# A change to a kernel

A Trainium2 kernel in raw Bass. Each change is traced through the code before it is run; then its result is given, and at the end why.

## The inputs

From the reference program:

~~~python
D_MODEL = 1024
BATCH = 1
SEQ = 1024
DEPTH = 2
DEC_BATCH = 8
DEC_SEQ = 1
PAST_LEN = 4096
PAGE_SIZE = 128
HEAD_DIM = 64
ROT_DIM = HEAD_DIM // 4
ROPE_THETA = 500000.0
DILATED_GROUPS = ((128, 1), (512, 4), (2048, 16))
N_GROUPS_A = len(DILATED_GROUPS)
N_HEADS_A = D_MODEL // HEAD_DIM
N_HEADS_B = D_MODEL // HEAD_DIM
N_KV_HEADS_B = 2
GQA_B = N_HEADS_B // N_KV_HEADS_B
WINDOW_B = 128
BLOCK_B = 128
D_FF = 2816
CONV_W = 3
N_MIXERS = 2
N_LAYERS_A = (DEPTH + 1) // 2
N_LAYERS_B = DEPTH // 2
ALPHA = (2.0 * DEPTH) ** 0.25
BETA = (8.0 * DEPTH) ** -0.25
LN_EPS = 1e-5
NEG_INF = -1e30
SCALE = 1.0 / math.sqrt(HEAD_DIM)
kernel_name = "hybrid_dilated_swa_sink_convffn_step"
~~~

The reference program's inputs, by name, type and shape:

~~~text
x_prompt: float32 [1, 1024, 1024]
x_sample: float32 [8, 1, 1024]
cache_a1: float32 [1, 8, 2, 128, 16, 64]
cache_a2: float32 [1, 8, 2, 512, 16, 64]
cache_a3: float32 [1, 8, 2, 2048, 16, 64]
cache_b: float32 [1, 8, 2, 128, 2, 64]
state_ffn: float32 [2, 8, 2, 2816]
w_qkv_a: float32 [1, 1024, 9216]
w_o_a: float32 [1, 1024, 1024]
w_qkv_b: float32 [1, 1024, 1280]
b_qkv_b: float32 [1, 1280]
sinks_b: float32 [1, 16]
w_o_b: float32 [1, 1024, 1024]
b_o_b: float32 [1, 1024]
w_up: float32 [2, 1024, 5632]
conv_w: float32 [2, 3, 2816]
conv_b: float32 [2, 2816]
w_down: float32 [2, 2816, 1024]
ln_g: float32 [2, 2, 1024]
ln_b: float32 [2, 2, 1024]
~~~

## The kernel

This version passes the check below. Parts that the changes do not touch are left out, as marked.

~~~python
import math
from contextlib import ExitStack
import numpy as np
import concourse.bass as bass
from concourse import mybir
F32 = mybir.dt.float32
F32R = mybir.dt.float32r
ALU = mybir.AluOpType
ACT = mybir.ActivationFunctionType
AX_X = mybir.AxisListType.X
P = 128
D = 1024
SEQ = 1024
NS = 8
T = SEQ + NS
PAST = 4096
HD = 64
NH = D // HD
ROT = HD // 4
THETA = 500000.0
GROUPS = ((128, 1), (512, 4), (2048, 16))
NG = len(GROUPS)
DIL = [d for _, d in GROUPS]
NKV_B = 2
# ... lines 25 to 28 left out
SCALE = 1.0 / math.sqrt(HD)
BIG = 1e30
KT = D // P
PAIRS = NH // 2
QT = SEQ // P
# ... lines 34 to 36 left out
CW = 352
KEYS = 128
def f32(ap):
    return ap.bitcast(F32)
def need(eng, sem, count):
    if isinstance(count, int) and count <= 0:
        return
    eng.wait_ge(sem, count)
# ... lines 45 to 48 left out
def semaphore(nc, name, sems):
    sems.append(nc.alloc_semaphore(name))
# ... lines 51 to 83 left out
SUPER = QT // 2
# ... lines 85 to 95 left out
def mixer_a(nc, x_hi, x_lo, dram, s_roll):
    ctx = ExitStack()
    sems = []
    with ctx:
        def sb(name, shape, dt=F32):
            return ctx.enter_context(nc.sbuf_tensor("a_" + name, shape, dt))
        def ps(name):
            return ctx.enter_context(nc.psum_tensor("a_" + name, [P, 512], F32))
        def sem(name):
            return semaphore(nc, "a_" + name, sems)
        raw = sb("raw", [P, 2, KT, P])
        v = sb("v", [P, QT, P])
        vt = sb("vt", [P, T])
        cos = sb("cos", [P, T])
        sin = sb("sin", [P, T])
        mask = sb("mask", [P, 2 * P])
        mask3 = sb("mask3", [P, P])
        ident = sb("ident", [P, P])
        ev = sb("ev", [P, 2, CW])
        rot = sb("rot", [P, CW])
        qp = sb("qp", [P, 2, CW])
# ... lines 117 to 127 left out
        qs, ks = (sb(name, [P, NG, PAIRS, NS]) for name in ("qs", "ks"))
# ... lines 129 to 131 left out
        with ExitStack() as lent:
            def sb_lent(name, shape, dt=F32R):
                return lent.enter_context(nc.sbuf_tensor("a_" + name, shape, dt))
# ... lines 135 to 141 stand in the diff
        pv_bank = ps("pv")
        x_bank = ps("vT_factors")
        s_const, s_xhi, s_xlo, s_sel, s_zero = (sem(x) for x in ("const", "xhi", "xlo", "selr", "zero"))
        x_in = [sem(f"x_in{i}") for i in range(KT)]
        w_in = [sem("w_in0"), sem("w_in1")]
        s_whi, s_wlo, s_gemm, s_evac = (sem(x) for x in ("whi", "wlo", "gemm", "evac"))
        s_shuf, s_t1, s_t2, s_qp, s_kq = (sem(x) for x in ("shuf", "t1", "t2", "qp", "kq"))
        kq_out = [sem("kq_out0"), sem("kq_out1")]
        s_vout, s_vtr, s_vev = (sem(x) for x in ("vout", "vtr", "vev"))
        s_scores, s_masked, s_probs, s_ptr, s_pt, s_pv, s_oev = (
            sem(x) for x in ("scores", "masked", "probs", "ptr", "pt", "pv", "oev"))
# ... lines 153 to 197 stand in the diff
        def steps(body):
            for u in range(-SUPER, NU + 2):
                body(u, u // SUPER, u % SUPER)
        def attends(u):
            return 0 <= u < NU
        def projects(i):
            return i + 1 < NI
        def pair_group(i):
            return divmod(i, NG)
        def merged(i, s):
            q, g = pair_group(i)
            if not 0 <= i < NI or q == 0 or g == 0 or s < 2:
                return None
            return q, 4 * (g - 1) + 2 * (s - 2)
# ... lines 212 to 217 stand in the diff
        def send_stats(queue, q):
            need(queue, s_stcp, q)
            need(queue, s_f, q - 1)
            queue.dma_start(dram["st_scr"], stT[:, :]).then_inc(s_stout, 16)
        def fetch_stats(queue, q, arrived, *which):
            need(queue, s_stout, q * 16)
            for w in which:
                src = dram["st_scr"][w * 48:(w + 1) * 48, :].rearrange("(g h j) i -> g (h j i)", g=NG, h=2)
                queue.dma_start(sr[:, w, 0, :], src[0].rearrange("(r i) -> r i", i=P)).then_inc(arrived, 16)
                for h in range(2):
                    row = src[1, h * SEQ:(h + 1) * SEQ].rearrange("(c b j i) -> b j c i", c=4, b=2, i=32)
                    for b in range(2):
                        queue.dma_start(
                            sr[8 * h + 4 * b:8 * h + 4 * b + 4, w, 1, :].rearrange("j (c i) -> j c i", c=4),
                            row[b]).then_inc(arrived, 16)
# ... lines 233 to 235 left out
        def store_merged(queue, p, tiles=slice(0, QT)):
            cols = slice(tiles.start * P, tiles.stop * P)
# ... lines 238 to 242 left out
        def _(sp_e):
            def load_block(b):
                need(sp_e, s_wlo, b - 1)
                sp_e.dma_start(raw[:, b % 2], dram["w_a"][b].rearrange("p (k c) -> p k c", k=KT)).then_inc(w_in[b % 2], 16)
# ... lines 247 to 253 left out
            for dst, name in ((cos, "cos"), (sin, "sin"), (mask, "mask_a"), (mask3, "mask_c"), (ident, "ident")):
                sp_e.dma_start(dst[:, :], dram[name]).then_inc(s_const, 16)
            sp_e.dma_start(vt[0:HD, 0:QT * P], dram["sel"]).then_inc(s_const, 16)
            load_block(2)
            pieces = [piece for it in range(4) for piece in roll_pieces(dram, it)]
# ... lines 259 to 286 stand in the diff
                if r < 3:
                    need(sp_e, s_qp, 6 * i1 + r + 1)
                    sp_e.dma_start(dram["kT"][g1][q1 * P:(q1 + 1) * P, off:off + width], qp[:, r % 2, 0:width]
                                   ).then_inc(kq_out[r % 2], 16)
            def body(u, i, s):
                q, g = pair_group(i)
                if attends(u):
                    roll(u)
                    if s == 0:
                        need(sp_e, s_evac, 9 * (i + 1))
# ... lines 297 to 323 stand in the diff
            sp_e.dma_start(dram["o_scr"].rearrange("(m p) s -> p m s", p=P)[:, :, SEQ:T], ot).then_inc(s_oout, 16)
            sp_e.wait_ge(s_oout, 16 * (PAIRS + 2))
            sp_e.wait_ge(s_vout, 16 * NI)
            sp_e.wait_ge(kq_out[0], 32 * NI)
            sp_e.wait_ge(kq_out[1], 16 * NI)
        @block.scalar
        def _(act):
            def split_w(b):
                act.wait_ge(w_in[b % 2], 16 * (b // 2 + 1))
                need(act, s_gemm, 3 * (b - 1))
                act.copy(w_hi[:, b % 2], raw[:, b % 2]).then_inc(s_whi, 1)
            split_w(0)
            for i in range(KT):
                act.wait_ge(x_in[i], 16)
                act.copy(x_hi[:, i, :], o[:, (i % 6) // NG, i % NG, :]).then_inc(s_xhi, 1)
# ... lines 339 to 346 left out
            def weigh(q):
                need(act, s_dd, q)
                act.activation(mw[:, :, :], dd[:, :, :], ACT.Exp).then_inc(s_mw, 1)
            def exponentials(u):
                i, s = divmod(u, SUPER)
                q, g = pair_group(i)
                for j in range(2):
                    w0 = first_key(u, j)
                    for h in range(2):
                        c = g * 16 + h * 8 + 2 * s + j
                        need(act, s_masked, 4 * u + 2 * j + h + 1)
                        act.activation(sp[:, u % 2, j, h, w0:], sp[:, u % 2, j, h, w0:], ACT.Exp,
                                       bias=st[:, q % 2, c:c + 1], scale=-1.0,
                                       accum_out=st[:, q % 2, 48 + c:49 + c]).then_inc(s_probs, 1)
            def evacuate_o(u):
                i, s = divmod(u, SUPER)
                q, g = pair_group(i)
                need(act, s_pv, 2 * u + 2)
                if g == 0 and s == 0:
                    need(act, s_oout, 16 * (q - 1))
                src = pv_bank[:, 0:2 * P].rearrange("p (i q) -> p i q", i=2)
                act.copy(pair_tokens(o[:, q % 2, g, 0:SEQ], g, s), pair_shape(src, g)).then_inc(s_oev, 1)
            def turned_probs(u):
                need(act, s_pv, 2 * u)
                for j in range(2):
                    c0 = 2 * first_key(u, j)
                    need(act, s_ptr, 2 * u + j + 1)
                    act.copy(pt[:, j, c0:], pt_bank[j][:, c0:]).then_inc(s_pt, 1)
            def evacuate_v(u, i, s):
                need(act, s_vtr, 2 * i + s + 1)
                need(act, s_pv, 2 * (u - 1))
                act.copy(v[:, 4 * s:4 * s + 4, :].rearrange("p a b -> p (a b)"), x_bank[:, :]).then_inc(s_vev, 1)
# ... lines 379 to 409 left out
            def body(u, i, s):
# ... lines 411 to 427 left out
                if projects(i):
                    turned = TURNED_AT[s]
                    for k, c in enumerate(CHUNKS_AT[s]):
                        if s > 0 and k < len(turned):
                            class_turned(i + 1, turned[k])
# ... lines 433 to 448 stand in the diff
        def _(pool):
            def split_w(b):
                pool.wait_ge(s_whi, b + 1)
                pool.tensor_tensor(w_lo[:, b % 2], raw[:, b % 2], f32(w_hi[:, b % 2]), ALU.subtract).then_inc(s_wlo, 1)
            def turn(i1, r):
                g1, k = i1 % NG, 6 * i1 + r
                off, width = CHUNKS[r % 3]
                need(pool, s_evac, 9 * i1 + r + 1)
                need(pool, s_kq, k - 1)
                need(pool, kq_out[r % 2], (32, 16)[r % 2] * i1 + (0, 0, 16, 16, 32, 16)[r])
                pool.tensor_tensor(qp[:, r % 2, 0:width], ev[:, r % 2, 0:width], cos[:, off:off + width],
                                   ALU.mult).then_inc(s_t2, 1)
                need(pool, s_t1, k + 1)
# ... lines 462 to 504 stand in the diff
            pool.wait_ge(s_vout, 16 * NI)
            for g in range(NG):
                pool.dma_start(vs[:, g], dram["vT"][g].rearrange("(m p) s -> p m s", p=P)[:, :, SEQ:T]).then_inc(s_dvs, 16)
        @block.vector
        def _(dve):
# ... lines 510 to 513 left out
                                  ALU.subtract).then_inc(s_xlo, 1)
            dve.wait_ge(s_const, 16 * 6)
# ... lines 516 to 521 stand in the diff
            def plain(ap, g):
                return ap if g == 0 else ap.rearrange("r (i c) -> r i c", c=DIL[g])
            def step(q, idx, ins):
                ins.then_inc(s_dve, 1)
                need(dve, s_dve, q * 8 + (idx + 1 - 8))
            def differences(q):
                if q < PAIRS:
                    need(dve, s_srin, q * (16 * 14))
                else:
                    dve.wait_ge(s_lcp, 1)
# ... lines 532 to 537 left out
            def factors(q):
# ... lines 539 to 541 left out
                den = sr[:, 1]
# ... lines 543 to 554 left out
            def replicate_stats(w):
# ... lines 556 to 561 left out
                cols = st[:, (PAIRS - 1) % 2, 48 * w:48 * w + 48]
# ... lines 563 to 578 left out
            def mask_scores(u):
# ... lines 580 to 582 left out
                for j in range(2):
                    w0 = first_key(u, j)
                    for h in range(2):
# ... lines 586 to 588 left out
                        dve.tensor_tensor_reduce(out=sp[:, u % 2, j, h, w0:],
                                                 in0=s_bank[h][:, 2 * P * j + w0:2 * P * (j + 1)], in1=mk,
                                                 scale=1.0, scalar=3.0e38, op0=ALU.add, op1=ALU.min,
                                                 accum_out=st[:, q % 2, c:c + 1]).then_inc(s_masked, 1)
            def turn(i1, r):
# ... lines 594 to 599 left out
                dve.tensor_tensor(rot[:, 0:width], rot[:, 0:width], sin[:, off:off + width], ALU.mult).then_inc(s_t1, 1)
            def body(u, i, s):
                q, g = pair_group(i)
                i0, s0 = divmod(u - 1, SUPER)
                if merged(i0, s0):
# ... lines 605 to 612 stand in the diff
                if u == NU:
                    replicate_stats(0)
                if u == NU:
                    replicate_stats(1)
                if attends(u) and q > 0 and g == 1 and s < 2:
# ... lines 618 to 622 left out
            nd = [0]
            def ordered(ins):
# ... lines 625 to 639 stand in the diff
                ordered(dve.reciprocal(den[:, col], den[:, col]))
# ... lines 641 to 646 stand in the diff
                                                 None, ALU.mult)
                last.then_inc(s_dn, 1)
# ... lines 649 to 655 stand in the diff
                ordered(dve.tensor_tensor(ot2, ot2, pn[:, 2], ALU.add))
            def own_heads(half):
                if half == 0:
                    dve.wait_ge(s_ddiag, 16)
                dve.wait_ge(s_val, NG * (half + 1))
                for x in range(2):
                    cols = slice(512 * x, 512 * x + 512)
                    last = dve.tensor_tensor(om[half][:, cols], v_banks[half][x][:, :], diag[:, cols], ALU.mult)
# ... lines 664 to 675 stand in the diff
                    own_values()
                if j == 3:
# ... lines 678 to 680 left out
            dve.tensor_tensor(ot, pv_bank[:, 0:PAIRS * NS].rearrange("p (m s) -> p m s", m=PAIRS), ot2,
                              ALU.add).then_inc(s_dot, 1)
        @block.tensor
        def _(pe):
            def stats_transpose(q):
# ... lines 686 to 688 left out
                pe.transpose(x_bank[0:96, 0:P], st[:, (q - 1) % 2, :], ident[:, :]).then_inc(s_sttr, 1)
# ... lines 690 to 716 left out
            def scores(u):
# ... lines 718 to 723 left out
                for j in range(2):
                    t, w0 = 2 * s + j, first_key(u, j)
                    for h in range(2):
                        rows = slice(HD * h, HD * h + HD)
                        q_cols, k_cols = slice(t * P, (t + 1) * P), slice((t - 1) * P + w0, (t + 1) * P)
                        pe.matmul(s_bank[h][:, 2 * P * j + w0:2 * P * (j + 1)], kq[i % 2][rows, 1, q_cols],
                                  kq[i % 2][rows, 0, k_cols], start=True, stop=True).then_inc(s_scores, 1)
            def weigh_values(u):
                i, s = divmod(u, SUPER)
                need(pe, s_oev, u)
                if s in (0, 2):
                    need(pe, s_vev, 2 * i + 1 + s // 2)
                for j in range(2):
                    need(pe, s_pt, 2 * u + j + 1)
                    b0 = first_key(u, j) // P
                    for b in range(b0, 2):
                        kt = 2 * s + j - 1 + b
                        for h in range(2):
                            c, rows = (2 * b + h) * P, slice(HD * h, HD * h + HD)
# ... lines 743 to 779 left out
            def body(u, i, s):
                if attends(u):
                    scores(u)
                if u == NU + 1:
# ... lines 784 to 793 stand in the diff
                    stats_transpose(stats_due(i, s))
                if merged(i, s):
                    spread_factors(*merged(i, s))
# ... lines 797 to 862 stand in the diff
                pe.wait_ge(s_dom, half + 1)
                dst = pv_bank[:, 0:PAIRS * NS].rearrange("p (m s) -> p m s", s=NS)
                for m in range(PAIRS):
                    last = pe.matmul(dst[:, m, 4 * half:4 * half + 4], om[half][:, m * P:(m + 1) * P], sel_b,
                                     start=True, stop=True)
# ... lines 868 to 881 stand in the diff
            gather_heads(0)
            for j in (4, 5):
                spread_factors(PAIRS, j)
            value_four(4)
# ... lines 886 to 894 left out
RING = 3
# ... lines 896 to 915 left out
NORM.sort(key=lambda x: x[2])
# ... lines 917 to 939 left out
def trunk(nc, x_hi, x_lo, banks, ring, zb, dram, layer):
# ... lines 941 to 945 left out
    with ctx:
        def sb(name, shape, dt=F32):
            return ctx.enter_context(nc.sbuf_tensor(f"t{layer}_" + name, shape, dt))
        def sem(name):
            return semaphore(nc, f"t{layer}_" + name, sems)
# ... lines 951 to 954 left out
        raw, w_hi, w_lo = ring
# ... lines 956 to 968 left out
        bias = sb("bias", [P, KT])
# ... lines 970 to 975 left out
        s_wlo = [sem("wlo_pool"), sem("wlo_dve")]
# ... lines 977 to 1476 left out
def mixer_b(nc, x_hi, x_lo, banks, ring, zb, dram):
    ctx = ExitStack()
    sems = []
    with ctx:
        def sb(name, shape, dt=F32):
            return ctx.enter_context(nc.sbuf_tensor("b_" + name, shape, dt))
        def sem(name):
            return semaphore(nc, "b_" + name, sems)
        raw, w_hi, w_lo = ring
        views = mixer_b_constants(zb)
        cos, sin, mask, ident, nsink, bias = (views[name] for name in ("cos", "sin", "mask", "ident", "nsink", "bias"))
# ... lines 1488 to 1492 left out
        vt = sb("vt", [P, T])
# ... lines 1494 to 1496 left out
        qp = sb("qp", [P, 2, CW])
# ... lines 1498 to 1504 left out
        den = sb("den", [P, 3, 2, 2])
        rden = sb("rden", [P, 3, 2, 2])
        qbd = sb("d_qbd", [P, NS, NKV_B, 16])
        vb = raw[:, 2, :].rearrange("p (b f) -> p b f", b=NS)
        kown = sb("d_kown", [P, NKV_B, NS])
        vs = sb("d_vs", [P, NKV_B, NS])
        probs = sb("d_probs", [P, 2, KEYS + 1])
        diag = sb("d_diag", [P, P])
        sel_h = sb("d_sel_h", [P, P])
        own = sb("d_own", [P, PAIRS, 4])
        own_x = sb("d_own_x", [P, 2, PAIRS, 4])
        dn = sb("d_dn", [P, 2, PAIRS, 4])
        pn = sb("d_pn", [P, PAIRS, NS])
# ... lines 1518 to 1522 left out
        nmx, dden, dts, des = (dsm[:, k, :] for k in range(4))
        kd = raw[:, 0:2, :].rearrange("p v (b k) -> p v b k", b=NS)
        om, pts = (sb(name, [P, 2, P])[:, :, :] for name in ("d_om", "d_pts"))
        kc = KEYS + 1
        gb = banks[6:8]
        gemm_bank = gb[0]
        s_bank, pt_bank, v_bank = banks[0:2], banks[2:4], banks[4:6]
        pv_bank = v_bank[0]
        s_prep, s_vt = sem("prep"), sem("vt")
        w_in = [sem("w_in0"), sem("w_in1")]
        s_whi, s_wlo, s_gemm, s_evac = (sem(x) for x in ("whi", "wlo", "gemm", "evac"))
        s_shuf, s_t1, s_t2, s_qp, s_rhi, s_rlo = (sem(x) for x in ("shuf", "t1", "t2", "qp", "rhi", "rlo"))
        r_out = [sem("r_out0"), sem("r_out1")]
        s_vout, s_vtr, s_vev = (sem(x) for x in ("vout", "vtr", "vev"))
# ... lines 1537 to 1541 left out
         s_dfin, s_dot) = (sem("d_" + x) for x in ("con", "k", "vs", "z", "key", "min", "exp", "es", "step", "norm", "tr", "pts",
                                                   "dn", "val", "om", "fin", "ot"))
# ... lines 1544 to 1550 left out
        TURNS = [(K0, 0), (Q0, 0), (K0, 1), (Q0, 1), (K0, 2), (Q0, 2)] + [(b, ch) for b in range(K1, NBLK) for ch in range(3)]
        HELD = (0, 2, 1, 3)
# ... lines 1553 to 1839 left out
            def ordered(ins):
                nd[0] += 1
                ins.then_inc(s_dstep, 1)
                dve.wait_ge(s_dstep, nd[0])
            def smallest():
                dve.wait_ge(s_dcon, 16 * 6)
                dve.wait_ge(s_dkey, 1)
                scores = gemm_bank[:, 0:2 * kc].rearrange("p (h c) -> p h c", h=2)[:, :, 1:]
                dve.tensor_scalar(dts, sink[:, 0:1].broadcast_to((P, 2)), -1.0, None, ALU.mult)
                ordered(dve.tensor_reduce(nmx, scores, op=ALU.min, axis=AX_X))
                ordered(dve.tensor_tensor(nmx, nmx, dts, ALU.min))
                dve.tensor_tensor(dts, nmx, sink[:, 0:1].broadcast_to((P, 2)), ALU.add).then_inc(s_dmin, 1)
            def normalise():
                dve.wait_ge(s_dexp, 2)
                dve.wait_ge(s_des, 1)
                ordered(dve.tensor_tensor(dden, dden, des, ALU.add))
                ordered(dve.reciprocal(dden, dden))
                dve.wait_ge(s_dz, 2)
                for half in range(2):
                    last = dve.tensor_scalar(probs[:, half, :], probs[:, half, :], dden[:, half:half + 1], None, ALU.mult)
                last.then_inc(s_dnorm, 1)
                dve.wait_ge(s_dnorm, 1)
                for half in range(2):
                    last = dve.tensor_scalar(dn[:, half], own[:, :, :], probs[:, half, KEYS:kc], None, ALU.mult)
                last.then_inc(s_dn, 1)
# ... lines 1865 to 1977 left out
            def key_products():
                pe.wait_ge(s_rhi, 3 * (2 + PAIRS))
                pe.wait_ge(s_evac, len(TURNS))
                pe.wait_ge(s_dk, 16 * 4)
                for half in range(2):
                    for own_key in range(2):
                        for kv in range(NKV_B):
                            for j in range(4):
                                b, c0 = 4 * half + j, half * kc + KEYS * own_key
                                rhs = kown[:, kv, b:b + 1] if own_key else kd[:, kv, b, :]
                                last = pe.matmul(gemm_bank[32 * j:32 * j + 16, c0:c0 + (1 if own_key else KEYS)],
                                                 qbd[:, b, kv, :], rhs, start=(kv == 0), stop=(kv == NKV_B - 1),
                                                 tile_position=(0, 32 * j))
                last.then_inc(s_dkey, 1)
# ... lines 1992 to 2044 left out
    for g, rows in ((2, 8), (1, 1), (0, 1), (3, 1)):
        src, dst = (dram["cache_b"], dram["roll_b"]) if g == 3 else (dram[f"cache{g}"], dram[f"roll{g}"])
# ... lines 2047 to 2060 left out
def build(nc, dram):
# ... lines 2062 to 2065 left out
    banks = [nc.alloc_psum_tensor(f"bank{i}", [P, 512], F32) for i in range(8)]
    ring = [nc.alloc_sbuf_tensor(name, [P, RING, KT * P], dt) for name, dt in (("raw", F32), ("w_hi", F32R), ("w_lo", F32R))]
# ... lines 2068 to 2073 left out
    with nc.Block() as block:
        @block.sync
        def _(sp):
            sp.wait_ge(s_roll, 16 * ROLLS)
def shape_constants():
# ... lines 2079 to 2083 left out
    cos, sin = np.ones((P, T), f), np.zeros((P, T), f)
    half = ROT // 2
# ... lines 2086 to 2091 left out
    out = dict(
        cos=cos, sin=sin, ident=np.eye(P, dtype=f),
# ... lines 2094 to 2108 left out
    own = lambda want: ((b4[:, None, None] == seqs) & want & real[:, None, None]).astype(f)
# ... lines 2110 to 2121 left out
def lay_out(x_prompt, x_sample, cache_a1, cache_a2, cache_a3, cache_b, state_ffn, w_qkv_a, w_o_a, w_qkv_b,
            b_qkv_b, sinks_b, w_o_b, b_o_b, w_up, conv_w, conv_b, w_down, ln_g, ln_b):
    ins = shape_constants()
    ins["xT"] = np.concatenate([x_prompt[0], x_sample[:, 0]], 0).T
    w = w_qkv_a[0].reshape(KT, P, NG, 3, PAIRS, P)[:, :, :, [1, 0, 2]]
    ins["w_a"] = w.transpose(4, 2, 3, 1, 0, 5).reshape(PAIRS * NG * 3, P, D)
    for g, cache in enumerate((cache_a1, cache_a2, cache_a3)):
# ... lines 2129 to 2135 stand in the diff
    twice = lambda a, kv: np.concatenate([a[..., HD * kv:HD * kv + HD]] * 2, -1)
    ins["w_b"] = weight_blocks(np.concatenate([twice(wk, 0), twice(wk, 1), wv, wq], 1))
    ins["bias_b"] = feature_tiles(np.concatenate([twice(bk, 0), twice(bk, 1), bv, bq]))
    ins["sinks"] = sinks_b[0]
    ins["sink_rows"] = np.tile(np.pad(sinks_b[0], (0, 32 - NH)), 4)[:, None]
# ... lines 2141 to 2158 left out
def kernel(**inputs):
    import concourse.bacc as bacc
    from concourse.bass_utils import run_bass_kernel_spmd
    ins = lay_out(**{k: np.asarray(v) for k, v in inputs.items()})
    nc = bacc.Bacc("TRN2", target_bir_lowering=False, num_devices=1)
    dram = {k: nc.dram_tensor(k, v.shape, F32, kind="ExternalInput").ap() for k, v in ins.items()}
    dram.update({k: nc.dram_tensor(k, s, F32, kind="ExternalOutput").ap() for k, s in OUTPUTS.items()})
    dram.update({k: nc.dram_tensor(k, s, F32, kind="Internal").ap() for k, s in SCRATCH.items()})
# ... lines 2167 to 2184 left out
~~~

## The check

Each version is built for the chip and then run in the instruction-level simulator with its race detector on. The run must end, and the outputs must be finite and agree with the reference within bounds. A version can fail by a data race, a semaphore race, a deadlock, NaN or inf, wrong values, a read of memory that it has not written, or a refusal by the build. The simulator fills memory that was never written with NaN and refuses most reads of bytes that still belong to an earlier tile.

## Change 1, to the kernel above

~~~diff
--- before.py
+++ after.py
@@ -135,7 +135,11 @@
             w_hi = sb_lent("w_hi", [P, 2, KT, P])
             w_lo = sb_lent("w_lo", [P, 2, KT, P])
             kq = [sb_lent(f"kq{i}", [P, 2, SEQ], F32) for i in range(2)]
-        units_kv = sb("units_kv", [P, 12, KT, P])
+        units_kv = sb("units_kv", [P, 13, KT, P])
+        kacc = sb("d_kacc", [P, 2, NG * (KEYS + 1)])
+        qbd = sb("d_qbd", [P, NS, 16])
+        own_qk = sb("d_own_qk", [P, NG, NS, 16])
+        head_rows = sb("d_head_rows", [P, 2])
         gb = [ps(f"gemm{i}") for i in range(2)]
         s_bank = [ps(f"scores{i}") for i in range(2)]
         pt_bank = [ps(f"probsT{i}") for i in range(2)]
@@ -153,45 +157,40 @@
         s_sttr, s_stcp, s_stout, s_srin, s_dve, s_dd, s_mw, s_f, s_fb, s_fbm, s_fbr, s_oout = (
             sem(x) for x in ("sttr", "stcp", "stout", "srin", "dve", "dd", "mw", "f", "fb", "fbm", "fbr", "oout"))
         s_rep, s_lst, s_lcp = (sem(x) for x in ("replicas", "last_stats", "last_copied"))
-        s_dcon, s_dvs, s_ddiag, s_qz, s_gz, s_qbd, s_key, s_val = (
-            sem("d_" + x) for x in ("con", "vs", "diag", "qz", "gz", "qbd", "key", "val"))
+        s_dcon, s_dvs, s_ddiag, s_qz, s_gz, s_qbd, s_key, s_val, s_kadd, s_ownk, s_own = (
+            sem("d_" + x) for x in ("con", "vs", "diag", "qz", "gz", "qbd", "key", "val", "kadd", "ownk", "own"))
         s_dmin, s_dexp, s_dstep, s_dnorm, s_dtr, s_dpts, s_dn, s_dfin, s_dpn, s_dom, s_dot = (
             sem("d_" + x) for x in ("min", "exp", "step", "norm", "tr", "pts", "dn", "fin", "pn", "om", "ot"))
-        ring = [raw[:, 0]] + [units_kv[:, k] for k in (0, 2, 4, 5, 8, 9, 1, 3, 10, 11, 6, 7)]
+        k_unit = units_kv[:, 8]
+        ring = [units_kv[:, k] for k in (9, 10, 11, 12)] + [raw[:, 0]]
+        ring += [units_kv[:, k] for k in (0, 2, 4, 5, 1, 3, 8, 6, 7)]
         RD = len(ring)
         d_in = [sem(f"d_unit{i}") for i in range(RD)]
-        qbd = [x.rearrange("p (b m c) -> p b m c", b=NS, m=KT) for x in (
-            cos[:, 0:NS * KT * 16], sin[:, 0:NS * KT * 16], raw[:, 1].rearrange("p a b -> p (a b)"))]
+        s_kin = sem("d_key_in")
         flat = ev[:, :, :].rearrange("p a b -> p (a b)")
         vs = flat[:, 0:192].rearrange("p (g m s) -> p g m s", g=NG, m=PAIRS)
         sel_h, sel_b, nmx, den = rot[:, 0:128], rot[:, 128:132], rot[:, 132:134], rot[:, 134:136]
         own = rot[:, 136:168].rearrange("p (m s) -> p m s", m=PAIRS)
         spread, one = rot[:, 168:313], rot[:, 312:313]
-        own_qk = qp[:, :, :].rearrange("p a b -> p (a b)")[:, 0:NG * NS * 16].rearrange("p (g b c) -> p g b c", g=NG, b=NS)
         only1, only2 = spread[:, 0:32], spread[:, 32:48]
         rows1 = spread[:, 48:112].rearrange("p (h b r) -> p h b r", h=2, b=2)
         rows2 = spread[:, 112:144].rearrange("p (h r) -> p h r", h=2)
         copies1 = [o[:, 0, 1 + w, 0:512].rearrange("p (b x i) -> p b x i", b=2, i=32) for w in range(2)]
         copies2 = [o[:, 0, 1 + w, 512:768].rearrange("p (x e) -> p x e", x=16) for w in range(2)]
         last_bank = x_bank, pt_bank[0]
-        probs = vt[:, 0:2 * NG * (KEYS + 1)].rearrange("p (h c) -> p h c", h=2)
+        probs = kacc[:, :, :]
         dn = vt[:, 776:968].rearrange("p (h g m s) -> p h g m s", h=2, g=NG, m=PAIRS)
         turned_sp = sp[:, :, :, :, :].rearrange("p a b c d -> p (a b c d)")
-        pts = turned_sp[:, 0:768].rearrange("p (h g r) -> p h g r", h=2, g=NG)
+        pts = vt[:, 0:768].rearrange("p (h g r) -> p h g r", h=2, g=NG)
         pn = turned_sp[:, 768:960].rearrange("p (g m s) -> p g m s", g=NG, m=PAIRS)
         ot, ot2 = (turned_sp[:, a:a + 64].rearrange("p (m s) -> p m s", m=PAIRS) for a in (960, 1024))
         om = [cos[:, 0:D], sin[:, 0:D]]
         diag = raw[:, 1].rearrange("p a b -> p (a b)")
-        key_bank, v_banks = gb, (s_bank, pt_bank)
+        v_banks = gb, s_bank
         kc = KEYS + 1
-        units = [("k", g, b) for g in range(NG) for b in range(NS)]
-        units += [("v", g, b) for half in range(2) for g in range(NG) for b in range(4 * half, 4 * half + 4)]
-        fours = len(units) // 8
-        before, slot_of, loads = [], [], []
-        for i in range(len(units)):
-            before.append(None if i < 9 or 16 <= i < 20 else i - 9 if i < 16 else i - RD)
-            slot_of.append(i if i < 9 else i - 7 if before[i] is None else slot_of[before[i]])
-            loads.append(1 if before[i] is None else loads[before[i]] + 1)
+        key_cols = pv_bank[:, 2 * P:4 * P].rearrange("p (h k) -> p h k", h=2)
+        own_cols = pv_bank[:, 2 * P:2 * P + 2 * NG].rearrange("p (h g) -> p h g", h=2)
+        units = [(g, b) for half in range(2) for g in range(NG) for b in range(4 * half, 4 * half + 4)]
         NI = PAIRS * NG
         NB = NI * 3
         NU = NI * SUPER
@@ -212,6 +211,8 @@
         def stats_due(i, s):
             q, g = pair_group(i)
             return q if 0 <= i < NI and q > 0 and g == 0 and s == 2 else None
+        def key_step(i):
+            return 0 if i == NI - 1 else 1
         def first_key(u, j):
             i, s = divmod(u, SUPER)
             return (1 - blocks_before(i % NG, 2 * s + j)) * P
@@ -259,28 +260,28 @@
             def roll(u):
                 for dst, src in pieces[2 * u:2 * u + 2]:
                     sp_e.dma_start(dst, src).then_inc(s_roll, 16)
-            def load_unit(i):
-                kind, g, b = units[i]
-                slot, prior = slot_of[i], before[i]
-                if i == 0:
+            def load_key(i):
+                q, g = pair_group(i)
+                need(sp_e, s_key, i)
+                sp_e.dma_start(k_unit, dram["k_dec0"][g * PAIRS + q]).then_inc(s_kin, 16)
+            def load_value(i):
+                g, b = units[i]
+                if i >= RD:
+                    sp_e.wait_ge(s_val, (i - RD) // 4 + 1)
+                elif i == 4:
                     sp_e.wait_ge(s_wlo, NB - 1)
-                elif i < 3:
+                elif i in (5, 6):
                     sp_e.wait_ge(s_gemm, 3 * (NB - 1))
-                elif i < 7:
+                elif i in (7, 8):
                     sp_e.wait_ge(s_scores, 4 * (NU - SUPER))
-                elif i < 9:
+                elif i in (9, 10):
                     sp_e.wait_ge(s_gemm, 3 * NB)
-                elif prior is None:
+                elif i == 11:
+                    sp_e.wait_ge(s_key, NI)
+                elif i > 11:
                     sp_e.wait_ge(s_scores, 4 * NU)
-                elif prior < len(units) // 2:
-                    sp_e.wait_ge(s_key, prior // 4 + 1)
-                else:
-                    sp_e.wait_ge(s_val, prior // 4 + 1 - fours)
-                if kind == "k":
-                    sp_e.dma_start(ring[slot], dram["k_dec0"][g * NS + b]).then_inc(d_in[slot], 16)
-                else:
-                    src = dram[f"cache{g}"][b, 1].rearrange("(k s) f -> k s f", s=DIL[g])[:, 0, :]
-                    sp_e.dma_start(ring[slot], src.rearrange("k (a f) -> k a f", a=KT)).then_inc(d_in[slot], 16)
+                src = dram[f"cache{g}"][b, 1].rearrange("(k s) f -> k s f", s=DIL[g])[:, 0, :]
+                sp_e.dma_start(ring[i % RD], src.rearrange("k (a f) -> k a f", a=KT)).then_inc(d_in[i % RD], 16)
             def store_turned(i1, r):
                 q1, g1 = pair_group(i1)
                 off, width = CHUNKS[r % 3]
@@ -297,27 +298,34 @@
                         sp_e.dma_start(dram["vT"][g][q * P:(q + 1) * P, :], vt[:, :]).then_inc(s_vout, 16)
                 if s in SPLIT_AT and i + 2 < NI:
                     load_block(3 * (i + 1) + SPLIT_AT[s] + 2)
-                if u == NU - SUPER - 3:
-                    load_unit(0)
+                if attends(u + SUPER) and s == 2:
+                    load_key(i + 1)
+                if u == SUPER:
+                    for k in range(4):
+                        load_value(k)
+                if u == NU - SUPER - 1:
+                    load_value(4)
                 if projects(i):
                     for r in TURNED_AT[s]:
                         store_turned(i + 1, r)
                 if u == NU - SUPER - 1:
-                    for k in range(1, 7):
-                        load_unit(k)
+                    for k in range(5, 9):
+                        load_value(k)
                 if stats_due(i, s):
                     send_stats(sp_e, stats_due(i, s))
                     fetch_stats(sp_e, stats_due(i, s), s_srin, 0, 1)
                 if attends(u) and q >= 2 and g == 0 and s == 1:
                     store_merged(sp_e, q - 2)
             steps(body)
-            for k in range(7, len(units) // 2 + RD):
-                load_unit(k)
-            sp_e.wait_ge(s_key, fours)
+            for k in (9, 10):
+                load_value(k)
+            sp_e.wait_ge(s_wlo, NB)
             sp_e.dma_start(diag, dram["diag0"]).then_inc(s_ddiag, 16)
+            for k in range(11, RD):
+                load_value(k)
             store_merged(sp_e, PAIRS - 2)
-            for k in range(len(units) // 2 + RD, len(units)):
-                load_unit(k)
+            for k in range(RD, len(units)):
+                load_value(k)
             for layer in range(2):
                 sp_e.dma_start(dram["roll_ffn"][layer], dram["ffn_rows"][layer, :, 1, :]).then_inc(s_roll, 16)
             sp_e.wait_ge(s_dot, 1)
@@ -433,16 +441,22 @@
                         if s == 0 and k == 2:
                             class_turned(i + 1, turned[0])
                         evacuate(i + 1, c)
+                if u == NU - 2:
+                    for half in range(2):
+                        act.wait_ge(s_dmin, half + 1)
+                        act.activation(probs[:, half, :], probs[:, half, :], ACT.Exp, scale=-1.0,
+                                       bias=nmx[:, half:half + 1], accum_out=den[:, half:half + 1]).then_inc(s_dexp, 1)
+                if u in (NU - 1, NU):
+                    half = u - (NU - 1)
+                    if half == 0:
+                        act.wait_ge(s_vout, 16 * NI)
+                        act.wait_ge(s_vtr, 2 * NI)
+                    for g in range(NG):
+                        act.wait_ge(s_dtr, half * NG + g + 1)
+                        act.copy(pts[:, half, g, :], key_cols[:, (half * NG + g) % 2, :]).then_inc(s_dpts, 1)
             steps(body)
             copy_last_stats(1)
             weigh(PAIRS)
-            for half in range(2):
-                act.wait_ge(s_dmin, half + 1)
-                act.activation(probs[:, half, :], key_bank[half][:, 0:NG * kc], ACT.Exp, scale=-1.0,
-                               bias=nmx[:, half:half + 1], accum_out=den[:, half:half + 1]).then_inc(s_dexp, 1)
-                for g in range(NG):
-                    act.wait_ge(s_dtr, half * NG + g + 1)
-                    act.copy(pts[:, half, g, :], (pv_bank, gb[0])[(half * NG + g) % 2][:, 0:P]).then_inc(s_dpts, 1)
             for half in range(2):
                 store_merged(act, PAIRS - 1, slice(4 * half, 4 * half + 4))
         @block.gpsimd
@@ -462,43 +476,40 @@
                 need(pool, s_t2, k + 1)
                 pool.tensor_tensor(qp[:, r % 2, 0:width], rot[:, 0:width], qp[:, r % 2, 0:width],
                                    ALU.add).then_inc(s_qp, 1)
+            def sample_queries(i):
+                q, g = pair_group(i)
+                need(pool, s_kq, 6 * (i + 1))
+                need(pool, s_key, i)
+                if g == 0:
+                    pool.memset(qbd[:, :, :], 0.0).then_inc(s_qz, 1)
+                    pool.wait_ge(s_qz, q + 5)
+                heads = slice(2 * q, 2 * q + 2)
+                of_head = head_rows[:, :].unsqueeze(1).broadcast_to((P, NS, 2))
+                pool.tensor_tensor(qbd[:, :, heads], qs[:, g, q, :].unsqueeze(2).broadcast_to((P, NS, 2)), of_head,
+                                   ALU.mult).then_inc(s_qbd, 1)
+                pool.wait_ge(s_qbd, i + 1)
+                pool.tensor_tensor(own_qk[:, g, :, heads], qbd[:, :, heads],
+                                   ks[:, g, q, :].unsqueeze(2).broadcast_to((P, NS, 2)), ALU.mult).then_inc(s_own, 1)
             pool.memset(vt[HD:P, 0:QT * P], 0.0).then_inc(s_zero, 1)
             pool.wait_ge(s_zero, 1)
             split_w(0)
+            pool.memset(own_qk[:, :, :, :], 0.0).then_inc(s_qz, 1)
+            pool.memset(head_rows[:, :], 0.0).then_inc(s_qz, 1)
+            pool.wait_ge(s_qz, 2)
+            for h in range(2):
+                pool.memset(head_rows[HD * h:HD * h + HD, h:h + 1], 1.0).then_inc(s_qz, 1)
+                pool.wait_ge(s_qz, 3 + h)
             def body(u, i, s):
                 if s in SPLIT_AT and 3 * (i + 1) + SPLIT_AT[s] < NB:
                     split_w(3 * (i + 1) + SPLIT_AT[s])
                 if i == -1 and s == 0:
                     pool.wait_ge(s_const, 16 * 6)
+                if attends(u) and s == 0:
+                    sample_queries(i)
                 if projects(i):
                     for r in TURNED_AT[s]:
                         turn(i + 1, r)
             steps(body)
-            pool.wait_ge(s_wlo, NB)
-            pool.memset(qbd[2], 0.0).then_inc(s_qz, 1)
-            pool.wait_ge(s_t2, 6 * NI)
-            pool.memset(qbd[0], 0.0).then_inc(s_qz, 1)
-            pool.wait_ge(s_t1, 6 * NI)
-            pool.memset(qbd[1], 0.0).then_inc(s_qz, 1)
-            pool.wait_ge(s_kq, 6 * NI)
-            pool.wait_ge(s_qz, NG)
-            for g in range(NG):
-                for h in range(2):
-                    rows = slice(HD * h, HD * h + HD)
-                    dst = qbd[g][rows].rearrange("r b m c -> r b (m c)")[:, :, h:h + 18 * (PAIRS - 1) + 1:18]
-                    last = pool.tensor_copy(dst, qs[rows, g].rearrange("r m s -> r s m"))
-            last.then_inc(s_qbd, 1)
-            pool.wait_ge(s_qbd, 1)
-            pool.wait_ge(kq_out[0], 32 * NI)
-            pool.wait_ge(kq_out[1], 16 * NI)
-            pool.memset(own_qk, 0.0).then_inc(s_qz, 1)
-            pool.wait_ge(s_qz, NG + 1)
-            for g in range(NG):
-                for h in range(2):
-                    rows = slice(HD * h, HD * h + HD)
-                    last = pool.tensor_tensor(own_qk[rows, g, :, h:16:2], qs[rows, g].rearrange("r m s -> r s m"),
-                                              ks[rows, g].rearrange("r m s -> r s m"), ALU.mult)
-            last.then_inc(s_qbd, 1)
             pool.wait_ge(s_qp, 6 * NI)
             for dst, name in ((sel_h, "sel_h"), (sel_b, "sel_b"), (own, "own"), (spread, "spread")):
                 pool.dma_start(dst, dram[name]).then_inc(s_dcon, 16)
@@ -516,6 +527,7 @@
             dve.wait_ge(s_zero, 1)
             dve.tensor_copy(f_both[:, :, :].rearrange("r g t -> r (g t)"), vt[:, 0:NG * P]).then_inc(s_sel, 1)
             dve.tensor_copy(sel[:, :, :].rearrange("r j f -> r (j f)"), vt[:, 0:QT * P]).then_inc(s_sel, 1)
+            dve.memset(pv_bank[:, 2 * P:4 * P], 0.0).then_inc(s_gz, 1)
             dve.wait_ge(s_sel, 2)
             def natural(ap3, g):
                 return ap3[:, g, :] if g == 0 else ap3[:, g, :].rearrange("r (c i) -> r i c", c=DIL[g])
@@ -605,8 +617,15 @@
                     merge_tile(merged(i0, s0)[0], merged(i0, s0)[1] + 1)
                 if attends(u):
                     mask_scores(u)
-                if u == NU - SUPER:
-                    clear_keys()
+                if attends(u) and s == key_step(i):
+                    add_keys(i)
+                if u == NU - 3:
+                    own_keys()
+                    smallest()
+                if u == NU - 1:
+                    for half in range(2):
+                        normalise(half)
+                    own_probs()
                 turned = list(TURNED_AT[s]) if projects(i) else []
                 if turned and s > 0:
                     turn(i + 1, turned.pop(0))
@@ -625,15 +644,23 @@
                 nd[0] += 1
                 ins.then_inc(s_dstep, 1)
                 dve.wait_ge(s_dstep, nd[0])
-            def clear_keys():
-                dve.wait_ge(s_evac, 9 * NI)
+            def add_keys(i):
+                q, g = pair_group(i)
+                cols = kacc[:, :, g * kc:g * kc + KEYS]
+                dve.wait_ge(s_key, i + 1)
+                need(dve, s_kadd, i + 1 - NG)
+                if q == 0:
+                    dve.tensor_copy(cols, key_cols).then_inc(s_kadd, 1)
+                else:
+                    dve.tensor_tensor(cols, cols, key_cols, ALU.add).then_inc(s_kadd, 1)
+            def own_keys():
+                dve.wait_ge(s_ownk, 1)
+                ordered(dve.tensor_copy(kacc[:, :, KEYS:NG * kc:kc], own_cols))
+            def smallest():
+                dve.wait_ge(s_dcon, 64)
+                dve.wait_ge(s_kadd, NI)
                 for half in range(2):
-                    dve.memset(key_bank[half][:, 0:NG * kc], 0.0).then_inc(s_gz, 1)
-            def smallest(half):
-                dve.wait_ge(s_dcon, 64)
-                dve.wait_ge(s_key, fours - 1 + half)
-                dve.tensor_reduce(nmx[:, half:half + 1], key_bank[half][:, 0:NG * kc], op=ALU.min,
-                                  axis=AX_X).then_inc(s_dmin, 1)
+                    dve.tensor_reduce(nmx[:, half:half + 1], kacc[:, half, :], op=ALU.min, axis=AX_X).then_inc(s_dmin, 1)
             def normalise(half):
                 col = slice(half, half + 1)
                 dve.wait_ge(s_dexp, half + 1)
@@ -641,6 +668,8 @@
                 dve.tensor_scalar(probs[:, half, :], probs[:, half, :], den[:, col], None, ALU.mult).then_inc(s_dnorm, 1)
             def own_probs():
                 dve.wait_ge(s_dnorm, 2)
+                dve.wait_ge(s_vout, 16 * NI)
+                dve.wait_ge(s_vtr, 2 * NI)
                 for half in range(2):
                     for g in range(NG):
                         last = dve.tensor_scalar(dn[:, half, g], own, probs[:, half, g * kc + KEYS:g * kc + KEYS + 1],
@@ -649,7 +678,7 @@
             def own_values():
                 dve.wait_ge(s_dvs, 16 * NG)
                 dve.wait_ge(s_dfin, 1)
-                ordered(dve.tensor_copy(pn, gb[1][:, 0:NG * PAIRS * NS].rearrange("p (g m s) -> p g m s", g=NG, m=PAIRS)))
+                ordered(dve.tensor_copy(pn, pt_bank[1][:, 0:NG * PAIRS * NS].rearrange("p (g m s) -> p g m s", g=NG, m=PAIRS)))
                 for g in range(NG):
                     ordered(dve.tensor_tensor(pn[:, g], pn[:, g], vs[:, g], ALU.mult))
                 ordered(dve.tensor_tensor(ot2, pn[:, 0], pn[:, 1], ALU.add))
@@ -664,12 +693,7 @@
                 last.then_inc(s_dom, 1)
             steps(body)
             differences(PAIRS)
-            smallest(0)
-            normalise(0)
             factors(PAIRS)
-            smallest(1)
-            normalise(1)
-            own_probs()
             for j in range(QT):
                 merge_tile(PAIRS, j)
                 if j == 1:
@@ -784,10 +808,20 @@
                     spread_stats(0)
                 if attends(u - 2):
                     weigh_values(u - 2)
+                if attends(u) and s == key_step(i):
+                    key_products(i)
+                if u == NU - 3:
+                    own_products()
                 if u == NU + 1:
                     spread_stats(1)
                 if attends(u - 1):
                     transpose_probs(u - 1)
+                if u == NU - 1:
+                    turn_probs(0)
+                if u == NU:
+                    turn_probs(1)
+                    value_four(0)
+                    value_four(1)
                 if attends(u) and s < 2:
                     transpose_v(i, s)
                 if stats_due(i, s):
@@ -797,66 +831,59 @@
                 if projects(i):
                     for c in CHUNKS_AT[s]:
                         chunk(i + 1, c)
-                elif u >= NU - SUPER:
-                    key_four(u - (NU - SUPER))
                 if merged(i, s):
                     spread_factors(merged(i, s)[0], merged(i, s)[1] + 1)
-            def arrived(i):
-                for j in range(4):
-                    pe.wait_ge(d_in[slot_of[i + j]], 16 * loads[i + j])
-            def key_four(n):
-                i, (_, g, b0) = 4 * n, units[4 * n]
-                half = b0 // 4
-                if n == 0:
-                    pe.wait_ge(s_qbd, 1)
-                if n < 2:
-                    pe.wait_ge(s_gz, n + 1)
-                arrived(i)
-                c0 = g * kc
-                for m in range(KT):
-                    for j in range(4):
-                        pe.matmul(key_bank[half][32 * j:32 * j + 16, c0:c0 + KEYS], qbd[g][:, b0 + j, m, :],
-                                  ring[slot_of[i + j]][:, m, :], start=(m == 0), stop=(m == KT - 1),
-                                  tile_position=(0, 32 * j))
-                if n == 0:
-                    pe.wait_ge(s_qbd, 2)
-                    pe.wait_ge(s_dcon, 64)
-                for j in range(4):
-                    last = pe.matmul(key_bank[half][32 * j:32 * j + 16, c0 + KEYS:c0 + KEYS + 1], own_qk[:, g, b0 + j, :],
-                                     one, start=True, stop=True, tile_position=(0, 32 * j))
+            def key_products(i):
+                q, g = pair_group(i)
+                if i == 0:
+                    pe.wait_ge(s_gz, 1)
+                pe.wait_ge(s_qbd, i + 1)
+                pe.wait_ge(s_kin, 16 * (i + 1))
+                need(pe, s_kadd, i)
+                for b in range(NS):
+                    half, j = divmod(b, 4)
+                    last = pe.matmul(key_cols[32 * j:32 * j + 16, half, :], qbd[:, b, :], k_unit[:, b, :],
+                                     start=True, stop=True, tile_position=(0, 32 * j))
                 last.then_inc(s_key, 1)
+            def own_products():
+                pe.wait_ge(s_dcon, 64)
+                pe.wait_ge(s_own, NI)
+                pe.wait_ge(s_kadd, NI)
+                for g in range(NG):
+                    for b in range(NS):
+                        half, j = divmod(b, 4)
+                        last = pe.matmul(own_cols[32 * j:32 * j + 16, half, g:g + 1], own_qk[:, g, b, :], one,
+                                         start=True, stop=True, tile_position=(0, 32 * j))
+                last.then_inc(s_ownk, 1)
             def turn_probs(half):
                 pe.wait_ge(s_dnorm, half + 1)
                 for g in range(NG):
                     k = half * NG + g
                     need(pe, s_dpts, k - 1)
-                    if k == 0:
-                        pe.wait_ge(s_oev, NU)
-                    pe.transpose((pv_bank, gb[0])[k % 2][:, 0:P], probs[:, half, g * kc:g * kc + KEYS], ident[:, :]
-                                 ).then_inc(s_dtr, 1)
+                    pe.transpose(key_cols[:, k % 2, :], probs[:, half, g * kc:g * kc + KEYS], ident[:, :]).then_inc(s_dtr, 1)
             def value_four(n):
-                i, (_, g, b0) = 4 * n + len(units) // 2, units[4 * n + len(units) // 2]
-                half = b0 // 4
-                arrived(i)
-                if n % NG == 0:
-                    pe.wait_ge(s_dpts, NG * (half + 1))
+                half, g = divmod(n, NG)
+                for j in range(4):
+                    i = 4 * n + j
+                    pe.wait_ge(d_in[i % RD], 16 * (i // RD + 1))
+                pe.wait_ge(s_dpts, n + 1)
                 if n == 0:
+                    pe.wait_ge(s_evac, 9 * NI)
+                if n == NG:
                     pe.wait_ge(s_masked, 4 * NU)
-                if n == NG:
-                    pe.wait_ge(s_pt, 2 * NU)
-                    pe.wait_ge(s_lcp, 2)
                 for x in range(2):
                     for j in range(4):
                         rows = slice(32 * j, 32 * j + 32)
-                        rhs = ring[slot_of[i + j]].rearrange("p a b -> p (a b)")[:, 512 * x:512 * x + 512]
+                        rhs = ring[(4 * n + j) % RD].rearrange("p a b -> p (a b)")[:, 512 * x:512 * x + 512]
                         last = pe.matmul(v_banks[half][x][rows, :], pts[:, half, g, rows], rhs, start=(g == 0),
                                          stop=(g == NG - 1), tile_position=(0, 32 * j))
                 last.then_inc(s_val, 1)
             def spread_own():
                 pe.wait_ge(s_dn, 1)
+                pe.wait_ge(s_pt, 2 * NU)
                 for half in range(2):
                     for g in range(NG):
-                        dst = gb[1][:, g * PAIRS * NS:(g + 1) * PAIRS * NS].rearrange("p (m s) -> p m s", s=NS)
+                        dst = pt_bank[1][:, g * PAIRS * NS:(g + 1) * PAIRS * NS].rearrange("p (m s) -> p m s", s=NS)
                         last = pe.matmul(dst[:, :, 4 * half:4 * half + 4], sel_h, dn[:, half, g], start=True, stop=True)
                 last.then_inc(s_dfin, 1)
             def gather_heads(half):
@@ -868,14 +895,10 @@
                 if half:
                     last.then_inc(s_dfin, 1)
             steps(body)
-            turn_probs(0)
-            value_four(0)
-            value_four(1)
+            spread_own()
+            value_four(2)
             for j in (0, 1):
                 spread_factors(PAIRS, j)
-            turn_probs(1)
-            spread_own()
-            value_four(2)
             for j in (2, 3):
                 spread_factors(PAIRS, j)
             value_four(3)
@@ -2129,7 +2152,7 @@
         ins[f"cache{g}"] = cache[0].reshape(NS, 2, cache.shape[3], D)
     ins["cache_b"] = cache_b[0].reshape(NS, 2, KEYS, NKV_B * HD)
     ins["k_dec0"] = np.concatenate([
-        ins[f"cache{g}"][:, 0, ::DIL[g]].reshape(NS, KEYS, KT, P).transpose(0, 3, 2, 1) for g in range(NG)])
+        ins[f"cache{g}"][:, 0, ::DIL[g]].reshape(NS, KEYS, PAIRS, P).transpose(2, 3, 0, 1) for g in range(NG)])
     ins["k_dec1"] = ins["cache_b"][:, 0].transpose(0, 2, 1)[:, :, None, :]
     wq, wk, wv = np.split(w_qkv_b[0], (NH * HD, NH * HD + P), axis=1)
     bq, bk, bv = np.split(b_qkv_b[0], (NH * HD, NH * HD + P))
~~~

### Trace

1. The hunks, in order.
- Allocation: `units_kv` grows to 13 units; new SBUF tensors `kacc` [P,2,387], `qbd` [P,8,16], `own_qk` [P,3,8,16], `head_rows`.
- Views: new semaphores `s_kadd`, `s_ownk`, `s_own`, `s_kin`; `k_unit` is unit 8; `ring` has 14 slots; `probs` moves to `kacc`, `pts` to `vt[:, 0:768]`; `v_banks = gb, s_bank`; `key_cols` and `own_cols` lie in `pv_bank` columns 256 to 511.
- `key_step`: 0 for the last i, else 1.
- Sync queue: `load_key`, `load_value`, new issue points, `diag` behind `s_wlo`.
- Scalar: decode Exp at u = NU-2, `pts` copies out of `key_cols` at NU-1 and NU.
- Pool: `sample_queries`, memsets; the old `qbd` and `own_qk` block is removed.
- Vector: memset of `pv_bank[:, 256:512]`, `add_keys`, `own_keys`, `smallest`, `own_probs` waits, `pn` from `pt_bank[1]`.
- Tensor: `key_products`, `own_products`, `turn_probs` into `key_cols`, `value_four`, `spread_own`.
- Host: `k_dec0` becomes [g*PAIRS+q][P, NS, KEYS].

2. Constants. PAIRS = 8, NG = 3, NI = 24, SUPER = 4, NB = 72, NU = 96, kc = 129, RD = 14, 24 units. Steps run u = -4 to 97.

3. Space. Each partition gains 4096 + 3096 + 512 + 1536 + 8 = 9248 bytes. The other allocations are left out, so the total cannot be formed. The 13 units are 52 KiB; the lent region is 8 + 8 + 16 = 32 KiB, so units 0 to 7 alias `w_hi`, `w_lo`, `kq`, and 8 to 12 lie beyond it.

4. Value slots against aliases. Slot 4 is `raw[:, 0]`, last read by block 70: `s_wlo >= 71`. Slots 5, 6 are units 0, 2 (slot 0 of `w_hi`, `w_lo`): `s_gemm >= 213`. Slots 7, 8 are units 4, 5 (`kq[0]`, last used by i = 22): `s_scores >= 368`. Slots 9, 10 wait for 216; slot 11 is `k_unit` and waits `s_key >= 24`; slots 12, 13 wait `s_scores >= 384`. Reloads i = 14 to 23 wait `s_val >= (i-14)//4+1`: i = 14 reuses slot 0 of four 0, i = 23 reuses slot 9 of four 2 and waits for 3. Each covers its previous reader.

5. `k_unit`. `load_key(i+1)` is issued at s = 2 of step group i, from u = -2 (key 0) to u = 90 (key 23), after `s_key >= i+1`. The reader waits `s_kin >= 16*(i+1)`. One load is in flight at a time, so the count is unambiguous.

6. `qbd` and `own_qk`. `s_qz` reaches 4 after the four initial memsets; at q the memset makes it q + 5, matching `pool.wait_ge(s_qz, q + 5)`. The overwrite waits `s_key >= i`; the Pool read for `own_qk` waits `s_qbd >= i+1`. The memset at i = 3 follows the `own_qk` product of i = 2, which reads `qbd` and increments only `s_own`; `sample_queries` never waits on `s_own`. This write after read on the Pool queue has program order alone, with `turn` instructions in between. It stays a possible race.

7. `kacc`. `add_keys(i)` copies at q = 0 (i = 0, 1, 2) and adds later after `s_kadd >= i-2`, the previous write of the same columns. Columns 128, 257, 386 come from `own_keys`. All 387 columns are written before `smallest`, which follows `ordered` and `s_kadd >= 24`. Rows 16 to 31 of each quadrant read the zeros of the memset, gated by `s_gz`.

8. Who now touches `pv_bank`? Two of the existing users: `evacuate_o` on ScalarE reads `pv_bank[:, 0:2 * P]` over 128 partitions after `need(act, s_pv, 2 * u + 2)`; `weigh_values` on TensorE waits `need(pe, s_oev, u)`. Its matmul lines are left out; `evacuate_o` waits on `s_pv` for data in this bank, and `weigh_values` waits for that evacuation. The new users share the same 2 KiB bank: `key_products` writes `key_cols` in all four quadrants, and `add_keys` reads it on VectorE. The Trainium skill, in "PSUM — Partial Sum Buffer", states that two different engines on one bank and quadrant collide even at disjoint columns, reads against reads included, and that guards must go by bank.

9. First trip of the new write. `key_products(0)` runs at u = 1, before any `weigh_values` (first at u = 2). It waits `s_gz`, `s_qbd`, `s_kin`; no ScalarE read of the bank has begun. `add_keys(0)` then reads `key_cols` after `dve.wait_ge(s_key, 1)`. TensorE goes on to u = 2 and `weigh_values(0)`. Its waits are `s_oev >= 0`, `s_vev >= 1`, `s_pt >= 1, 2`. None is `s_kadd`. Is there an indirect edge? `s_pt` comes from `turned_probs(0)`, behind `s_ptr`, `s_probs` and `mask_scores(0)`, which precedes `add_keys(0)` on VectorE. `scores(2)`, whose waits are left out, can depend on `mask_scores(1)` at most among printed Vector steps of u = 1 that touch the score banks, and that is also issued before `add_keys(0)`. So the Vector read of the bank is unordered with the TensorE write for unit 0.

10. Second trip, from printed lines alone. At u = 5 TensorE issues `weigh_values(3)`, which increments `s_pv` up to 8, then at once `key_products(1)`. `evacuate_o(3)` starts on `s_pv >= 8` and reads columns 0 to 255. `key_products(1)` waits `s_qbd >= 2`, `s_kin >= 32`, `s_kadd >= 1`, and no `s_oev`. An evacuation of unit 3 cannot precede `weigh_values(3)`, and no wait lies between that and the key matmuls to carry its completion. TensorE writes and ScalarE reads one bank with nothing ordering them. `add_keys(1)` is likewise unordered with `evacuate_o(3)`. The pattern repeats for every i up to 23 (u = 92, after `weigh_values(90)`).

11. Tail in the same bank. The removed `pe.wait_ge(s_oev, NU)` guarded the first transpose into `pv_bank`. Now `turn_probs(0)` at u = 95 follows `weigh_values(93)` with waits on `s_dnorm` and `s_dpts` only, and the ScalarE `pts` copies overlap `weigh_values(94)` and `(95)`. These are further bank overlaps, met later.

12. Remaining places. `pts` and `dn` in `vt` wait `s_vout >= 384` and `s_vtr >= 48`. `value_four(0)` waits `s_evac >= 216` for `gb`; `value_four(3)` waits `s_masked >= 384` for `s_bank`. `spread_own` waits `s_pt >= 192`; the removed `s_lcp` wait concerned `pt_bank[0]`, which no decode step now writes. `rot` views load after `s_qp >= 144`. The Pool operands are all SBUF and the PSUM memset is fp32 on VectorE, both legal. `k_unit[:, b, :]` is [features, keys], matching the new `k_dec0`.

13. Weighing. A refusal for space cannot be shown from the printed lines. The byte-level hand-offs, counts and layout hold, apart from the possible Pool overlap of step 6. The bank sharing of steps 9 and 10 lacks an ordering edge on every schedule and arises at u = 1 to 2, and plainly at u = 5. The forecast is a data race, a PSUM bank conflict on `pv_bank`.

Verdict before the run: it fails with a data race (chance of passing: 30 in 100).

### Result

The version failed with a data race.

~~~text
PsumBankConflict: PSUM bank conflict (core 0): PE WRITE(a_pv) and the earlier DVE READ(a_pv) both use PSUM bank 6, partitions 0-31, and nothing orders them: the earlier instruction is DVE instruction #42 and engine PE is only synchronized with DVE instructions through #41.
Prior Instruction I-5038 : DVE TensorCopy wait:S[a_d_key]>=1 out=[dt.float32@a_d_kacc_set:[[774, 128], [387, 2], [1, 128]]] in=[dt.float32@a_pv_set+256:[[512, 128], [1, 256]]]  update:S[a_d_kadd]++1
Current Instruction I-7646 :  PE Matmult wait:S[a_pt]>=1 out=[dt.float32@a_pv_set:[[512, 64], [1, 128]]] in=[dt.float32@a_pt_set+256:[[1024, 128], [1, 128]], dt.float32@a_v_set:[[1024, 128], [1, 64]]] start_tensor_calc=True stop_tensor_calc=True tile_size=(128, 64) tile_position=(0, 0) 
~~~

## Trying a fix

Step 9 found this fault: `add_keys(0)` is the DVE TensorCopy I-5038, and `weigh_values(0)` is the PE matmul I-7646, which waits only for `s_pt`. Steps 10 and 11 name the overlaps with ScalarE in the same bank, mended here too.

~~~diff
--- before.py
+++ after.py
@@ -656,8 +656,8 @@
             def own_keys():
                 dve.wait_ge(s_ownk, 1)
-                ordered(dve.tensor_copy(kacc[:, :, KEYS:NG * kc:kc], own_cols))
+                dve.tensor_copy(kacc[:, :, KEYS:NG * kc:kc], own_cols).then_inc(s_kadd, 1)
             def smallest():
                 dve.wait_ge(s_dcon, 64)
-                dve.wait_ge(s_kadd, NI)
+                dve.wait_ge(s_kadd, NI + 1)
                 for half in range(2):
                     dve.tensor_reduce(nmx[:, half:half + 1], kacc[:, half, :], op=ALU.min, axis=AX_X).then_inc(s_dmin, 1)
@@ -807,10 +807,14 @@
                 if u == NU + 1:
                     spread_stats(0)
+                if attends(u) and s == key_step(i):
+                    need(pe, s_oev, u - 2)
+                    key_products(i)
+                    pe.wait_ge(s_kadd, i + 1)
+                if u == NU - 3:
+                    pe.wait_ge(s_oev, u - 2)
+                    own_products()
+                    pe.wait_ge(s_kadd, NI + 1)
                 if attends(u - 2):
                     weigh_values(u - 2)
-                if attends(u) and s == key_step(i):
-                    key_products(i)
-                if u == NU - 3:
-                    own_products()
                 if u == NU + 1:
                     spread_stats(1)
@@ -858,8 +862,10 @@
             def turn_probs(half):
                 pe.wait_ge(s_dnorm, half + 1)
+                pe.wait_ge(s_oev, NU - 2 + half)
                 for g in range(NG):
                     k = half * NG + g
-                    need(pe, s_dpts, k - 1)
+                    need(pe, s_dpts, k)
                     pe.transpose(key_cols[:, k % 2, :], probs[:, half, g * kc:g * kc + KEYS], ident[:, :]).then_inc(s_dtr, 1)
+                pe.wait_ge(s_dpts, NG * (half + 1))
             def value_four(n):
                 half, g = divmod(n, NG)
@@ -881,4 +887,5 @@
             def spread_own():
                 pe.wait_ge(s_dn, 1)
+                pe.wait_ge(s_oev, NU)
                 pe.wait_ge(s_pt, 2 * NU)
                 for half in range(2):
~~~

Key and own products now follow `s_oev >= u - 2`, and their Vector reads finish before `weigh_values(u - 2)`. The turned probabilities take the bank one at a time, between evacuations. Counts reach `s_kadd` 25 and `s_dpts` 6. The main risks are a deadlock through the left-out order of the ScalarE body and a second fault in the moved buffers; no space is added. A pass is somewhat likelier than not. Chance of passing: 66 in 100.

The patched version passed the check.

The patched version's pass, not on a chip, confirms that `pv_bank` is ordered; the patch cures the fault. The mends for steps 10 and 11 and `pe.wait_ge(s_oev, NU)` were not tested alone. The words "which waits only for `s_pt`" hold for the instruction I-7646 as the message prints it; `weigh_values(0)` as a whole also has `need(pe, s_vev, 2 * i + 1 + s // 2)`. In `turn_probs`, `need(pe, s_dpts, k - 1)` let a transpose write the bank while ScalarE still copied the previous one out of it; `need(pe, s_dpts, k)` orders that pair too.

## Why change 1 failed

Two engines in one PSUM bank and quadrant must be ordered even on disjoint columns; the Trainium skill, "PSUM — Partial Sum Buffer", states this. Before the change, the key sums lay in `gb`, `weigh_values` and `evacuate_o` took turns in `pv_bank` through `s_pv` and `s_oev`, and the first tail transpose waited for `s_oev` to reach `NU`. The change put `key_cols` into `pv_bank`, and nothing made `weigh_values(0)` on TensorE wait for the read in `add_keys(0)` on VectorE.

A chip would be harmed whenever the two accesses overlap: the same page states that the hardware raises a collision error and colliding reads mostly return wrong data.

The trace in hindsight. Step 9 decided the case. It rested partly on left-out lines (the matmul target, the waits of `scores`); the message confirms the bank and the missing edge. The overlaps of steps 10 and 11 were not reached in the failing run. The space doubt of step 3 is settled, since the kernel built and ran. Step 6 is false where it says that the write after the read has program order alone and stays a possible race. After each `own_qk` product but the last (i = 23) a `turn` issues a later Pool multiply and waits for its completion with `need(pool, s_t2, k + 1)`. Each Q7 core takes its instructions in order, so the product is complete before the next write of `qbd`. Step 3's alias layout rested on unseen allocator behaviour; the pass reports no conflict there.

To carry over. When a change puts a new view into spare columns of a PSUM bank that is already in use, list every engine that touches the bank and check that any two accesses by different engines to the same quadrant are ordered, directly or through other waits, reads against reads included; disjoint columns do not separate them.
